# A change to a kernel

A Trainium2 kernel in raw Bass. Each change is traced through the code before it is run; then its result is given, and at the end why.

## The inputs

From the reference program:

~~~python
D_MODEL = 1024
BATCH = 1
SEQ = 1024
DEPTH = 1
DEC_BATCH = 8
DEC_SEQ = 1
PAST_LEN = 8192
PAGE_SIZE = 128
GLA_HEADS = 4
GLA_DV = D_MODEL // GLA_HEADS
GLA_DK = GLA_DV // 2
GLA_GATE_RANK = 16
GLA_TAU = 16.0
GLA_QK = GLA_HEADS * GLA_DK
GLA_V = GLA_HEADS * GLA_DV
ML_HEADS = 4
ML_DH = D_MODEL // ML_HEADS
ML_W = ML_HEADS * ML_DH
CONV_W = 4
CHUNK = 64
PEER_HEADS = 8
PEER_DQ = 256
N_KEYS = 128
N_EXPERTS = N_KEYS * N_KEYS
PEER_TOPK = 16
TOKEN_BLOCK = 256
EPS = 1e-6
SPLITS = (GLA_QK, GLA_QK, GLA_V, GLA_V, GLA_GATE_RANK,
          ML_W, ML_W, ML_W, ML_HEADS, ML_HEADS, ML_W,
          D_MODEL, D_MODEL)
N_IN = (2 * GLA_QK + 2 * GLA_V + GLA_GATE_RANK + 4 * ML_W + 2 * ML_HEADS + 2 * D_MODEL)
kernel_name = "gla_mlstm_peer_hybrid_step"
_drawn_inputs = setup_inputs
def setup_inputs(seed: int = 0) -> dict:
    key = jax.random.key(seed)
    ks = jax.random.split(key, 24)
    nrm = jax.random.normal
    f32 = jnp.float32
    d = D_MODEL
    inp = {}
    inp['x_prompt'] = nrm(ks[0], (BATCH, SEQ, d), f32)
    inp['x_sample'] = nrm(ks[1], (DEC_BATCH, DEC_SEQ, d), f32)
    inp['state_gla'] = 0.3 * nrm(ks[2], (DEPTH, DEC_BATCH, GLA_HEADS, GLA_DK, GLA_DV), f32)
    inp['state_mlstm_c'] = 0.3 * nrm(ks[3], (DEPTH, DEC_BATCH, ML_HEADS, ML_DH, ML_DH), f32)
    inp['state_mlstm_n'] = 0.3 * nrm(ks[4], (DEPTH, DEC_BATCH, ML_HEADS, ML_DH), f32)
    inp['state_mlstm_m'] = nrm(ks[5], (DEPTH, DEC_BATCH, ML_HEADS), f32)
    inp['state_conv'] = nrm(ks[6], (DEPTH, DEC_BATCH, CONV_W - 1, 2 * ML_W), f32)
    inp['norm1_g'] = 1.0 + 0.02 * nrm(ks[7], (DEPTH, d), f32)
    inp['w_in'] = nrm(ks[8], (DEPTH, d, N_IN), f32) * d ** -0.5
    inp['gla_w2'] = nrm(ks[9], (DEPTH, GLA_GATE_RANK, GLA_QK), f32) * GLA_GATE_RANK ** -0.5
    inp['gla_b2'] = 0.1 * nrm(ks[10], (DEPTH, GLA_QK), f32)
    inp['gla_norm_g'] = 1.0 + 0.02 * nrm(ks[11], (DEPTH, GLA_V), f32)
    inp['conv_w'] = nrm(ks[12], (DEPTH, CONV_W, 2 * ML_W), f32) * CONV_W ** -0.5
    inp['conv_b'] = 0.02 * nrm(ks[13], (DEPTH, 2 * ML_W), f32)
    inp['ml_i_b'] = 0.1 * nrm(ks[14], (DEPTH, ML_HEADS), f32)
    inp['ml_f_b'] = (jnp.linspace(3.0, 6.0, ML_HEADS, dtype=f32)[None, :]
                     + 0.1 * nrm(ks[15], (DEPTH, ML_HEADS), f32))
    inp['ml_norm_g'] = 1.0 + 0.02 * nrm(ks[16], (DEPTH, ML_W), f32)
    inp['w_out'] = nrm(ks[17], (DEPTH, d, d), f32) * d ** -0.5
    inp['norm2_g'] = 1.0 + 0.02 * nrm(ks[18], (DEPTH, d), f32)
    inp['peer_wq'] = nrm(ks[19], (DEPTH, d, PEER_HEADS * PEER_DQ), f32) * d ** -0.5
    inp['peer_subkeys'] = nrm(ks[20], (DEPTH, 2, N_KEYS, PEER_DQ // 2), f32) * (PEER_DQ // 2) ** -0.5
    inp['peer_u'] = nrm(ks[21], (DEPTH, N_EXPERTS, d), f32) * d ** -0.5
    inp['peer_v'] = nrm(ks[22], (DEPTH, N_EXPERTS, d), f32) * PEER_HEADS ** -0.5
    inp['final_g'] = 1.0 + 0.02 * nrm(ks[23], (d,), f32)
    return inp
def setup_inputs(seed=0):
    import zlib
    import numpy as np
    out = dict(_drawn_inputs(seed))
    spreads = {}
    factors = {'gla_norm_g': 43.977, 'ml_norm_g': 48.198, 'final_g': 24.081, 'norm2_g': 13.971}
    for name, (base, spread) in spreads.items():
        noise = np.random.default_rng([zlib.crc32(name.encode()), seed]).standard_normal(out[name].shape)
        drawn = base * np.exp(spread * noise) if base else spread * noise
        out[name] = jnp.asarray(drawn.astype(out[name].dtype))
    for name, factor in factors.items():
        out[name] = (out[name] * factor).astype(out[name].dtype)
    return out
~~~

## The kernel

This version passes the check below. Parts that the changes do not touch are left out, as marked.

~~~python
from contextlib import ExitStack
import concourse.bass as bass
from concourse import mybir
F32 = mybir.dt.float32
U32 = mybir.dt.uint32
I32 = mybir.dt.int32
ALU = mybir.AluOpType
ACT = mybir.ActivationFunctionType
AX_X = mybir.AxisListType.X
P = 128
D = 1024
T = 1024
NS = 8
# ... lines 14 to 17 left out
CHUNKS = T // P
TAU = 16.0
EPS = 1e-6
CONV = 4
MLW = 1024
# ... lines 23 to 26 left out
PH = 8
NK = 128
TOPK = 16
SLOTS = PH * TOPK
# ... lines 31 to 33 left out
class Chain:
    def __init__(self, eng, sem, per_step=0, mark=None):
        self.eng, self.sem, self.per_step, self.mark = eng, sem, per_step, mark
        self.base, self.count = 0, 0
    def step(self, n):
# ... lines 39 to 56 left out
    for turn in range(3):
        chain(eng.tensor_scalar(u, y, v, y, ALU.mult, ALU.mult))
        chain(eng.tensor_scalar(u, u, -0.5, 1.5, ALU.mult, ALU.add))
        last = eng.tensor_scalar(y, y, u, None, ALU.mult)
# ... lines 61 to 67 left out
    for turn in range(3):
# ... lines 69 to 71 left out
        last = eng.tensor_tensor(y, y, u, ALU.mult)
# ... lines 73 to 75 left out
def norm1_and_gates(nc, io, res):
    used = []
    with ExitStack() as ctx:
        def sb(name, shape, dt=F32):
            return ctx.enter_context(nc.sbuf_tensor("a_" + name, shape, dt))
        def psum(name, shape):
            return ctx.enter_context(nc.psum_tensor("a_" + name, shape, F32))
        def sem(name):
            used.append(nc.alloc_semaphore(name=name))
            return used[-1]
        x = sb("x", [P, 2, D])
        squares = sb("squares", [P, D])
# ... lines 88 to 111 left out
        rows = sb("rows", [P, P])
# ... lines 113 to 121 left out
        squares_done = sem("a_squares_done")
# ... lines 123 to 143 left out
        w_in = io["w_in"].rearrange("(k p) n -> p k n", p=P)
# ... lines 145 to 155 left out
        def _(pool):
            ident, mask = res["ident"], res["upper"]
            nc.gpsimd.memset(ident[:], 0.0).then_inc(ident_done, 1)
# ... lines 159 to 174 left out
        def _(sp):
# ... lines 176 to 178 left out
            sp.dma_start(w_lr[:], w_in[:, :, C_LR:C_LR + RANK]).then_inc(params_loaded, 16)
            sp.dma_start(w_if[:], w_in[:, :, C_BI:C_BI + 2 * HEADS]).then_inc(params_loaded, 16)
# ... lines 181 to 212 left out
        def _(act):
# ... lines 214 to 218 left out
            def square(chunk):
                n, b, r, turn = chunk
                act.wait_ge(x_loaded[b], 16 * (turn + 1))
                nc.scalar.activation(squares[0:r, :], x[0:r, b, :], ACT.Square,
                                     accum_out=stat[0:r, b, 0:1]).then_inc(squares_done, 1)
# ... lines 224 to 261 left out
        def _(pe):
            ident = res["ident"]
# ... lines 264 to 274 left out
            def gates(chunk, ahead):
# ... lines 276 to 292 left out
                nc.tensor.transpose(rT_ps[0:w, :], rows[:, 0:w], ident[:]).then_inc(rT_done, 1)
            chunks(pe, transpose_x, gates)
        @block.vector
        def _(dve):
# ... lines 297 to 305 left out
            def root(chunk):
                n, b, w, turn = chunk
                norm_chain.step(n)
                dve.wait_ge(squares_done, done(n + 1))
                rsqrt_mean(norm_chain, nc.vector, stat[0:w, b], D).then_inc(rstd_done, 1)
# ... lines 311 to 377 left out
GROUPS = (((C_AQ, DK), (C_AK, DK), (C_AV, DV)), ((C_BQ, DV), (C_BK, DV)), ((C_AG, DV), (C_GA, DV)),
          ((C_BO, DV), (C_GB, DV)), ((C_BV, DV),))
NG = len(GROUPS)
WIDTH = [sum(w for _, w in g) for g in GROUPS]
SUB = 32
NSUB = P // SUB
# ... lines 384 to 399 left out
def mixer(nc, io, res):
    with ExitStack() as ctx:
        def sb(name, shape, dt=F32):
            return ctx.enter_context(nc.sbuf_tensor("b_" + name, shape, dt))
        def psum(name, shape):
            return ctx.enter_context(nc.psum_tensor("b_" + name, shape, F32))
        def sem(name):
            sems.append(nc.alloc_semaphore(name=name))
            return sems[-1]
# ... lines 409 to 433 left out
        cbuf = sb("cbuf", [P, 2, 4, CONV - 1 + P])
# ... lines 435 to 481 left out
        pj = [psum(f"pj{i}", [P, 512]) for i in range(2)]
# ... lines 483 to 497 left out
        proj_done = [sem(f"b_proj_done{g}") for g in range(NG)]
        evac_done = [sem(f"b_evac_done{g}") for g in range(NG)]
        exp_done = [sem(f"b_exp_done{g}") for g in range(NG)]
# ... lines 501 to 512 left out
        y_done = sem("b_y_done")
# ... lines 514 to 518 left out
        squares_done = sem("b_squares_done")
# ... lines 520 to 527 left out
        s_proj_done = [sem(f"b_s_proj_done{g}") for g in range(NG)]
        s_evac_done = [sem(f"b_s_evac_done{g}") for g in range(NG)]
# ... lines 530 to 570 left out
        def _(sp):
# ... lines 572 to 585 left out
            def step(h, c, b, ahead):
                n = h * C0 + c
                if ahead:
                    sp.wait_ge(proj_done[NG - 1], done(n + 1))
# ... lines 590 to 601 left out
            def load_sample(h):
                for a in range(2):
                    cols = bass.ds(a * MLW + h * DV, DV)
                    to = slice(a * DV, (a + 1) * DV)
                    sp.dma_start(s_hist[:, :, to], io["state_conv"][:, :, cols]).then_inc(s_loaded, 16)
                    sp.dma_start(s_taps[:, 0:CONV, to], io["conv_w"][:, cols].partition_broadcast(NS))\
                        .then_inc(s_loaded, 16)
                    sp.dma_start(s_taps[:, CONV, to], io["conv_b"][cols].partition_broadcast(NS)).then_inc(s_loaded, 16)
# ... lines 610 to 622 left out
            def store_sample(h):
# ... lines 624 to 633 left out
                for a in range(2):
                    cols = bass.ds(a * MLW + h * DV, DV)
                    to = slice(a * DV, (a + 1) * DV)
                    sp.dma_start(io["s_conv"][:, 0:CONV - 2, cols], s_hist[:, 1:, to]).then_inc(s_stored, 16)
                    sp.dma_start(io["s_conv"][:, CONV - 2, cols], s_bqk[:, to]).then_inc(s_stored, 16)
            def load_head(h):
                sp.wait_ge(proj_done[NG - 1], done(h * C0))
# ... lines 641 to 675 left out
        def _(pe):
            ident = res["ident"]
# ... lines 678 to 695 left out
            def step(h, c, b, turn, turn1, first_head=None, next_head=None):
# ... lines 697 to 813 left out
        def _(act):
# ... lines 815 to 827 left out
            def evacuate(g, n, b, turn):
                act.wait_ge(proj_done[g], done(n + 1))
                if g == 0:
                    act.wait_ge(s3_done, done(n - 1))
                    nc.scalar.activation(qkv[:, b, :], pj[0][:], ACT.Copy).then_inc(evac_done[0], 1)
                elif g == 1:
                    act.wait_ge(t1_done, done(n - 1))
                    nc.scalar.activation(bqk[:, b, :], pj[1][:], ACT.Copy).then_inc(evac_done[1], 1)
                elif g == 2:
                    act.wait_ge(evac_done[2], done(n))
                    logistic(0, n, eA[:], pj[0][:]).then_inc(exp_done[2], 1)
                elif g == 3:
                    act.wait_ge(gateB_done, done(n))
                    logistic(1, n, eB[:], pj[1][:]).then_inc(evac_done[3], 1)
                else:
                    act.wait_ge(s3_done, done(n))
                    nc.scalar.activation(v1[:, 0:DV], pj[0][:, 0:DV], ACT.Copy).then_inc(evac_done[4], 1)
            def step(h, c, b, turn, ahead):
# ... lines 846 to 859 left out
                act.wait_ge(y_done, done(n + 1))
# ... lines 861 to 875 left out
                nc.scalar.activation(sq[:, 1, :], num[:, 0:DV], ACT.Square, scale=den[:, 2:3], accum_out=stat[:, 0, 1:2])\
                    .then_inc(squares_done, 1)
# ... lines 878 to 885 left out
            with act.Fori(0, HEADS) as h:
                turn = h * (C0 // 2)
                act.wait_ge(s_proj_done[0], done(h + 1))
                nc.scalar.activation(s_qkv[:], pj[0][0:NS, :], ACT.Copy).then_inc(s_evac_done[0], 1)
                act.wait_ge(s_proj_done[1], done(h + 1))
                act.wait_ge(s_stored, 128 * h + 128)
                nc.scalar.activation(s_bqk[:], pj[1][0:NS, :], ACT.Copy).then_inc(s_evac_done[1], 1)
# ... lines 893 to 896 left out
                nc.scalar.activation(s_eA, pj[0][0:NS, :], ACT.Exp, scale=-1.0).then_inc(s_exp_done, 1)
                act.wait_ge(s_proj_done[3], done(h + 1))
                act.wait_ge(gateB_done, done(h * C0))
                nc.scalar.activation(s_eB, pj[1][0:NS, :], ACT.Exp, scale=-1.0).then_inc(s_evac_done[3], 1)
                act.wait_ge(s_proj_done[4], done(h + 1))
                nc.scalar.activation(s_v[:], pj[0][0:NS, 0:DV], ACT.Copy).then_inc(s_evac_done[4], 1)
# ... lines 903 to 919 left out
        def _(dve):
            ident = res["ident"]
# ... lines 922 to 935 left out
            def gate_a(n, h, b):
# ... lines 937 to 940 left out
                nc.vector.tensor_tensor(gateA[:, b, :], pj[0][:, 0:DV], gtmp[:], ALU.mult).then_inc(evac_done[2], 1)
# ... lines 942 to 952 left out
            def step(h, c, b, turn, ahead):
# ... lines 954 to 972 left out
                nc.vector.tensor_copy(cbuf[:, b, :, 0:CONV - 1], cbuf[:, 1 - b, :, P:]).then_inc(cbuf_done, 1)
# ... lines 974 to 990 left out
                last.then_inc(y_done, 1)
# ... lines 992 to 1015 left out
                dve.wait_ge(squares_done, done(n + 1))
# ... lines 1017 to 1120 left out
            with dve.Fori(0, HEADS) as h:
# ... lines 1122 to 1138 left out
                with dve.Fori(0, C0 // 2 - 1) as j:
                    step(h, 2 * j, 0, turn + j, True)
                    step(h, 2 * j + 1, 1, turn + j, True)
                step(h, C0 - 2, 0, turn + C0 // 2 - 1, True)
                step(h, C0 - 1, 1, turn + C0 // 2 - 1, False)
    nc.clear_and_free_semaphores(sems)
    nc.all_engine_barrier()
# ... lines 1146 to 1156 stand in the diff
        eng.wait_ge(sem, count)
def place(m):
    return m // C1, C0 + m % C1, m % 2
COST = {"out": 3.6, "norm2": 4.5, "hT": 2.4, "q": 3.6, "qT": 0.8, "sc": 0.8, "best": 2.4, "sums": 2.2, "pick": 2.6,
        "softmax": 1.0, "idxT": 0.5, "p": 3.6, "gate": 2.0, "pre": 2.5, "t1": 1.5, "powers": 1.2, "conv": 1.0,
        "kq": 1.8, "tap": 1.2, "ev": 0.7, "y": 1.2, "ey": 0.7, "qk": 3.0, "s2": 3.0, "s2e": 1.2, "att": 1.5, "s3": 3.2,
        "num": 1.3, "squares2": 1.0, "cst": 1.3, "mix": 4.5, "s4": 0.8, "mT": 0.5, "pause": 30.0}
def begin_items(n):
    order = [("tile_in", n, 0)] + [("search_in", n, 0)] if n in (0, C0) else [("tile_in", n, 0)]
    if n == C0:
        order += [("pause", n, 0)]
    return order + [("out", n, k) for k in range(4)] + [("norm2", n, 0), ("x2_out", n, 0)]
def search_items(n, after_head, ending):
    order = [("hT", n, 0)]
# ... lines 1171 to 1187 left out
    return order
def prepare_items(n, ending=()):
# ... lines 1190 to 1197 stand in the diff
            order += [("gate", 0, g)]
    order += [("chunk_in", 2, 0)]
    for m in range(STEPS):
        x = m + 1
        def project(g):
            if x == STEPS:
                return []
            more = [("w_in", x // C1 + 1, g)] if x % C1 == C1 - 1 and x + 1 < STEPS else []
            if g == NG - 1 and x + 2 < STEPS:
                more += [("chunk_in", x + 2, 0)]
            return [("p", x, 2 * g), ("p", x, 2 * g + 1)] + more
        def ahead(*items):
# ... lines 1210 to 1219 stand in the diff
        order += [("mix", m, 0)] + ahead(("ev", x, 3)) + [("s4", m, 0)] + ahead(("ev", x, 4))
        order += [("mT", m, 0), ("mix_out", m, 0)]
        if m + 2 < STEPS:
            order += [("gates_in", m + 2, 0)]
        if last:
            order += [("state_out", m // C1, 0)]
            if m + 1 < STEPS:
                order += [("state_in", m // C1 + 1, 0)]
        order += ahead(("gate", x, 3))
        if x < STEPS and x % C1 == C1 - 1 and x + 1 < STEPS:
            order += [("gain_in", x // C1 + 1, 0)]
    return order
# ... lines 1232 to 1251 stand in the diff
                slot.append(("v", i, o))
            k = o + V_LAG if i >= 0 else o + EARLY
            if i + 1 < CHUNKS and k < SLOTS:
                slot.append(("u", i + 1, k))
            slots.append(slot)
        lead = [[("u", i + 2, k)] for k in range(V_LAG)] if i + 2 < CHUNKS else [[]] * V_LAG
        n = i + 1
        ends = []
# ... lines 1260 to 1271 stand in the diff
def merged_schedule():
    def early_rows(hd):
# ... lines 1274 to 1277 left out
    order = with_rows_in(begin_items(0), 0) + search_items(0, early_rows, [])
# ... lines 1279 to 1284 left out
    spans = [(with_rows_in(chain(range(1, C0)), 1), SLOTS - 64, 2 * SLOTS - 20),
             (mixer_items(), 2 * SLOTS - 20, C0 * SLOTS - 64),
# ... lines 1287 to 1292 left out
    for items, lo, hi in spans:
        cost = [COST.get(what, 0.0) for what, n, k in items]
        done_cost, total = 0.0, sum(cost)
# ... lines 1296 to 1304 left out
def merged(nc, io, res):
    with ExitStack() as ctx:
        def sb(name, shape, dt=F32):
            return ctx.enter_context(nc.sbuf_tensor("c_" + name, shape, dt))
        def psum(name, shape):
            return ctx.enter_context(nc.psum_tensor("c_" + name, shape, F32))
        def sem(name):
            return ctx.enter_context(nc.semaphore("c_" + name))
        weights = res["weights"]
        extra = sb("extra", [P, EXTRA])
# ... lines 1315 to 1354 left out
        cbuf = take(4 * (CONV - 1 + P)).rearrange("p (k t) -> p k t", k=4)
# ... lines 1356 to 1365 left out
        statB = take(8).rearrange("p (a b) -> p a b", a=4)
        comb = take(1)
# ... lines 1368 to 1375 stand in the diff
        yt = sb("yt", [P, D])
        Z = sb("Z", [P, ZT * SUB + SUB])
# ... lines 1378 to 1396 left out
        fstat = sb("fstat", [P, 4])
# ... lines 1398 to 1403 left out
        pj = [psum(f"pj{i}", [P, 512]) for i in range(2)]
# ... lines 1405 to 1407 left out
        acc = [psum(f"acc{i}", [P, 512]) for i in range(2)]
        pk = psum("pk", [P, 512])
# ... lines 1410 to 1414 left out
        x_loaded = sem("x_loaded")
        x2_stored = sem("x2_stored")
# ... lines 1417 to 1422 stand in the diff
        zeros_done = sem("zeros_done")
# ... lines 1424 to 1429 left out
        hT_copied = sem("hT_copied")
# ... lines 1431 to 1442 left out
        v_loaded = [sem(f"v_loaded{i}") for i in range(RV)]
        u_used = sem("u_used")
        v_used = sem("v_used")
# ... lines 1446 to 1448 left out
        fill_done = sem("fill_done")
        gelu_s_done = sem("gelu_s_done")
        w_sel_done = sem("w_sel_done")
        residual_done = sem("residual_done")
        squares_done = sem("squares_done")
        y_done = sem("y_done")
        y_stored = sem("y_stored")
# ... lines 1456 to 1464 left out
        w_loaded = [sem(f"w_loaded{g_}") for g_ in range(NG)]
# ... lines 1466 to 1471 stand in the diff
        proj_done = [sem(f"proj_done{g_}") for g_ in range(NG)]
        evac_done = [sem(f"evac_done{g_}") for g_ in range(NG)]
# ... lines 1474 to 1486 left out
        yconv_done = sem("yconv_done")
# ... lines 1488 to 1499 left out
        ident = res["ident"]
        order = merged_schedule()
        u_turn = {(n, k): at for at, (what, n, k) in
                  enumerate([item for item in order if item[0] in ("u", "us")])}
        v_turn = {(n, k): at for at, (what, n, k) in
                  enumerate([item for item in order if item[0] in ("v", "vs")])}
        f_turn = {n: at for at, (what, n, k) in enumerate([item for item in order if item[0] == "final"])}
        def rows_of(n):
            return P if n < CHUNKS else NS
# ... lines 1509 to 1514 left out
        def _(sp):
            def search_in(n):
                if n:
                    sp.wait_ge(mT_done, STEPS)
                    sp.wait_ge(mix_stored, 16 * STEPS)
# ... lines 1520 to 1523 left out
                else:
                    for c in range(2):
                        sp.dma_start(vb[:, c, 0:DK], io["peer_subkeys"][c]).then_inc(keys_loaded, 16)
                    sp.dma_start(fg[:], io["final_g"].partition_broadcast(P)).then_inc(fg_loaded, 16)
                sp.dma_start(g2, io["norm2_g"].partition_broadcast(P)).then_inc(params_loaded, 16)
                sp.dma_start(wq_b, io["peer_wq"].rearrange("(k p) n -> p k n", p=P)[:, 5:KT, :]).then_inc(wq_loaded, 16)
            def tile_in(n):
                after(sp, x2_stored, 16 * n)
                after(sp, out_done, n)
# ... lines 1533 to 1538 left out
            def x2_out(n, rows):
                sp.wait_ge(h2_done, n + 1)
                sp.dma_start(res["x2_d"][n, 0:rows], x2[0:rows]).then_inc(x2_stored, 16)
                sp.dma_start(res["h2_d"][n, 0:rows], h2p[0:rows]).then_inc(h2_stored, 16)
            def h2_in(n):
                sp.wait_ge(h2_stored, 16 * n + 16)
# ... lines 1545 to 1560 stand in the diff
                sp.wait_ge(h2_stored, 16 * CHUNKS + 16)
                sp.wait_ge(u_used, u_turn[CHUNKS - 2, SLOTS - 1] + 1)
                for to in places:
                    sp.dma_start(h2[to, 0, :], res["h2_d"][CHUNKS, 0:NS]).then_inc(rows_loaded, 16)
                sp.wait_ge(idx_done, CHUNKS * PH + PH)
                for k, to in enumerate(places):
                    sp.dma_start(idx_r[to, :], idx[0:NS, slot, :, k]).then_inc(places_loaded, 16)
                sp.wait_ge(g_done, CHUNKS + 1)
                for k, to in enumerate(places):
                    sp.dma_start(g_r[to, :], g[0:NS, slot].rearrange("p (h k) -> p h k", h=PH)[:, :, k])\
# ... lines 1571 to 1584 left out
            def chunk_in(x):
                h, c, b = place(x)
                if x >= 2:
                    sp.wait_ge(proj_done[NG - 1], x - 1)
# ... lines 1589 to 1594 left out
            def weights_in(h, group):
                after(sp, proj_done[group], h * C1)
                at = 0
                for first, width in GROUPS[group]:
                    sp.dma_start(w[group][:, :, at:at + width],
                                 io["w_in"].rearrange("(k p) n -> p k n", p=P)
                                 [:, :, first + h * width:first + (h + 1) * width]).then_inc(w_loaded[group], 16)
                    at += width
            def gates_in(m):
# ... lines 1604 to 1606 left out
                sp.dma_start(mb[:, b, :], res["m_d"][h, c * P:(c + 1) * P].partition_broadcast(P)).then_inc(m_loaded[b], 16)
                sp.dma_start(dcy[:, b, :], res["decay_d"][c, :, h * P:(h + 1) * P]).then_inc(m_loaded[b], 16)
# ... lines 1609 to 1618 stand in the diff
                sp.dma_start(io["p_c"][h].rearrange("(t p) v -> p t v", p=P), C[:, :, 0:DV]).then_inc(state_stored, 16)
                sp.dma_start(io["p_n"][h].rearrange("(t p) -> p t", p=P),
                             C[:, :, DV:DV + 1].rearrange("p t a -> p (t a)")).then_inc(state_stored, 16)
            def conv_out(m):
                h = m // C1
# ... lines 1624 to 1631 left out
            for what, n, k in order:
# ... lines 1633 to 1636 left out
                elif what == "x2_out":
                    x2_out(n, rows_of(n))
# ... lines 1639 to 1645 stand in the diff
                    spread_sample()
                elif what == "mixer_in":
# ... lines 1648 to 1652 left out
                elif what == "w_in":
                    weights_in(n, k)
                elif what == "gates_in":
                    gates_in(n)
                elif what == "state_in":
# ... lines 1658 to 1668 stand in the diff
            nc.gpsimd.memset(Z[:], 0.0).then_inc(zeros_done, 1)
            def gather(out, table, at, loaded):
                nc.gpsimd.indirect_dma_start(out=out, out_offset=None, in_=io[table],
                                             in_offset=bass.IndirectOffsetOnAxis(ap=at, axis=0)).then_inc(loaded, 16)
            for what, n, k in order:
                if what == "u":
                    turn, b = u_turn[n, k], n % RING
                    if k % TOPK == 0:
                        pool.wait_ge(idx_done, n * PH + k // TOPK + 1)
                    after(pool, u_used, turn - RU + 1)
                    gather(ub[:, turn % RU, :], "peer_u", idx[:, b, k // TOPK, k % TOPK:k % TOPK + 1],
                           u_loaded[turn % RU])
                elif what == "v":
                    turn, t = v_turn[n, k], token(k)
# ... lines 1683 to 1698 left out
        def _(pe):
            for what, n, k in order:
                rows, b, hh = rows_of(n), n % 2, n * PH + k
                if what == "out":
                    half, part = k // 2, k % 2
# ... lines 1704 to 1726 left out
                elif what == "q":
# ... lines 1728 to 1731 left out
                    pe.wait_ge(hT_copied, n + 1)
# ... lines 1733 to 1739 left out
                elif what == "qT":
                    pe.wait_ge(q_copied, hh + 1)
                    after(pe, qT_copied, hh)
                    after(pe, idxT_copied, min(n, CHUNKS))
                    for c in range(2):
                        last = nc.tensor.matmul(pY[:, c * P:c * P + rows], qs[0:rows, c * DK:(c + 1) * DK],
                                                ident[0:rows, 0:rows], start=True, stop=True)
                    last.then_inc(qT_done, 1)
                elif what == "sc":
                    pe.wait_ge(qT_copied, hh + 1)
                    after(pe, scores_used, hh)
# ... lines 1751 to 1754 left out
                elif what == "idxT":
                    pe.wait_ge(idx_done, n * PH + PH)
                    pe.wait_ge(qT_copied, n * PH + PH)
# ... lines 1758 to 1776 stand in the diff
                    if part == 0:
                        pe.wait_ge(h_loaded[b], 16 * (n // 2) + 16)
# ... lines 1779 to 1781 left out
                        else:
                            after(pe, evac_done[4 - g_], n)
                    for kt in range(4 * part, 4 * part + 4):
                        last = nc.tensor.matmul(pj[g_ % 2][:, 0:WIDTH[g_]], hc[:, b, kt, :], w[g_][:, kt, :],
                                                start=(kt == 0), stop=(kt == KT - 1))
                    if part == 1:
                        last.then_inc(proj_done[g_], 1)
                elif what == "t1":
                    pe.wait_ge(evac_done[0], n + 1)
                    pe.wait_ge(evac_done[1], n + 1)
                    after(pe, mT_done, n)
                    after(pe, mix_done, n)
                    for t in range(4):
                        nc.tensor.transpose(pW[:, t * P:(t + 1) * P], bqk[:, t * P:(t + 1) * P], ident[:])
                    for t in range(2):
                        last = nc.tensor.transpose(pY[:, t * P:(t + 1) * P], qkv[:, b, t * DK:(t + 1) * DK], ident[:])
# ... lines 1798 to 1804 stand in the diff
                                         qI[:, i * SUB:(i + 1) * SUB], start=True, stop=True)
                    nc.tensor.transpose(pW[:, 2 * P:3 * P], kI[:, NSUB, :], ident[:])
                    for t in range(2):
                        nc.tensor.matmul(pY[:, 384:512], qkT[:, 2 + t, :], qkT[:, t, :], start=(t == 0), stop=(t == 1))
                    for t in range(2):
                        nc.tensor.transpose(pW[:, t * P:(t + 1) * P], qkT[:, 2 + t, :], ident[:])
# ... lines 1811 to 1829 left out
                elif what == "s4":
                    pe.wait_ge(mix_done, n + 1)
                    for t in range(2):
# ... lines 1833 to 1861 stand in the diff
            act.wait_ge(zeros_done, 1)
            act_chain = Chain(act, act_order)
            def logistic(to, of):
                act_chain(nc.scalar.activation(to, of, ACT.Exp, scale=-1.0))
                act_chain(nc.scalar.activation(to, to, ACT.Ln, bias=1.0))
                return nc.scalar.activation(to, to, ACT.Exp, scale=-1.0)
            for what, n, k in order:
                rows, b, hh = rows_of(n), n % 2, n * PH + k
                if what == "hT":
# ... lines 1871 to 1880 left out
                    last.then_inc(hT_copied, 1)
# ... lines 1882 to 1908 left out
                elif what == "ey":
                    act.wait_ge(yconv_done, n + 1)
                    logistic(ey, y).then_inc(ey_done, 1)
                elif what == "ev":
                    act.wait_ge(proj_done[k], n + 1)
                    if k == 0:
                        after(act, s3_done, n - 1)
                        nc.scalar.activation(qkv[:, b, :], pj[0][:], ACT.Copy).then_inc(evac_done[0], 1)
                    elif k == 1:
                        after(act, t1_done, n)
                        after(act, conv_stored, 32 * (n // C1))
                        nc.scalar.activation(bqk, pj[1][:], ACT.Copy).then_inc(evac_done[1], 1)
                    elif k == 2:
                        after(act, gateB_done, n)
                        logistic(eA, pj[0][:]).then_inc(gate_in_done, 1)
                    elif k == 3:
                        act.wait_ge(evac_done[2], n + 1)
                        logistic(eA, pj[1][:]).then_inc(evac_done[3], 1)
                    else:
                        after(act, s3_done, n)
                        nc.scalar.activation(v1[:, 0:DV], pj[0][:, 0:DV], ACT.Copy).then_inc(evac_done[4], 1)
# ... lines 1930 to 1943 left out
                elif what == "mT":
                    act.wait_ge(s4_done, n + 1)
                    after(act, mix_stored, 16 * n)
# ... lines 1947 to 1951 left out
                elif what == "gelu":
                    act.wait_ge(u_used, u_turn[n, SLOTS - 1] + 1)
                    after(act, w_done, n)
# ... lines 1955 to 1976 stand in the diff
                    heads = slice(k * PH // 2, (k + 1) * PH // 2)
                    act.wait_ge(u_used, u_turn[n, (k + 1) * PH // 2 - 1] + 1)
                    nc.scalar.activation(a_r[:, heads], a_r[:, heads], ACT.Gelu).then_inc(gelu_s_done, 1)
        @block.vector
        def _(dve):
# ... lines 1982 to 1987 left out
            nc.vector.tensor_reduce(sel[:], ident[:].rearrange("p (k t) -> p t k", t=NS), AX_X, ALU.add)\
# ... lines 1989 to 1992 left out
            def norm2(n, b, rows):
# ... lines 1994 to 1998 left out
                for half in range(2):
                    cols = slice(half * 512, (half + 1) * 512)
# ... lines 2001 to 2063 left out
            def before_step(m):
# ... lines 2065 to 2069 left out
                nc.vector.tensor_copy(refs[:, 0:NSUB], dcy[:, b, SUB // 2 - 1::SUB])
                step_chain(nc.vector.tensor_copy(refs[:, NSUB:], dcy[:, b, P - 1:P]))
                nc.vector.tensor_tensor(dif[:, 0:NSUB + 1, :], bc(refs, 2, P), bc(dcy[:, b, :], 1, NSUB + 1), ALU.subtract)
                step_chain(nc.vector.tensor_tensor(dif[:, NSUB + 1, :].rearrange("p (i t) -> p i t", i=NSUB),
                                                   dcy[:, b, :].rearrange("p (i t) -> p i t", i=NSUB),
                                                   bc(refs[:, 0:NSUB], 2, SUB), ALU.subtract))
                nc.vector.tensor_scalar(dif_flat, dif_flat, TAU * CLAMP, None, ALU.min).then_inc(dif_done, 1)
                nc.vector.tensor_scalar(pw, mb[:, b, :], gate_of(c, h, 0), 0.0, ALU.subtract, ALU.max)\
                    .then_inc(pw_in_done, 1)
# ... lines 2079 to 2085 stand in the diff
                dve.wait_ge(dif_exp_done, m + 1)
                dve.wait_ge(e0_done, m + 1)
                nc.vector.scalar_tensor_tensor(out=qI, in0=pY[:, 0:P], scalar=GLA_SCALE, in1=dif[:, NSUB + 1, :],
# ... lines 2089 to 2091 left out
                nc.vector.tensor_tensor(kI, bc(pY[:, P:2 * P], 1, NSUB + 1), dif[:, 0:NSUB + 1, :], ALU.mult)
# ... lines 2093 to 2106 left out
            def gate(x, g_):
# ... lines 2108 to 2114 left out
                if g_ == 2:
                    nc.vector.tensor_tensor(gateA[:, b, :], pj[0][:, 0:DV], gtmp, ALU.mult).then_inc(evac_done[2], 1)
# ... lines 2117 to 2135 left out
            def mix_heads(m):
# ... lines 2137 to 2141 left out
                after(dve, s4_done, m)
# ... lines 2143 to 2149 left out
            def final_norm(n, rows):
                chain = final_chain
                dve.wait_ge(fg_loaded, 16)
# ... lines 2153 to 2165 stand in the diff
                    norm2(n, b, rows)
                elif what == "best":
# ... lines 2168 to 2177 left out
                elif what == "u":
                    turn = u_turn[n, k]
# ... lines 2180 to 2182 left out
                    nc.vector.tensor_tensor_reduce(ub[:, turn % RU, :], ub[:, turn % RU, :], h2[:, b, :], 1.0, 0.0,
                                                   ALU.mult, ALU.add, a[:, b, k:k + 1]).then_inc(u_used, 1)
                elif what == "weigh":
# ... lines 2186 to 2191 stand in the diff
                    turn = u_turn[n, k]
                    if k == 0:
                        dve.wait_ge(rows_loaded, 32 * TOPK)
                    dve.wait_ge(u_loaded[turn % RU], 16 * (turn // RU) + 16)
                    nc.vector.tensor_tensor_reduce(ub[:, turn % RU, :], ub[:, turn % RU, :], h2[:, 0, :],
                                                   1.0, 0.0, ALU.mult, ALU.add, a_r[:, k:k + 1]).then_inc(u_used, 1)
# ... lines 2198 to 2210 left out
                elif what == "y":
# ... lines 2212 to 2219 left out
                    else:
                        last.then_inc(yconv_done, 1)
# ... lines 2222 to 2233 left out
def build(nc, io):
    with ExitStack() as ctx:
        ctx.enter_context(nc.allow_non_contiguous_dma(reason="small vectors laid over partitions"))
        def sb(name, shape, dt=F32):
            return ctx.enter_context(nc.sbuf_tensor(name, shape, dt))
        def dram(name, shape):
            return nc.dram_tensor(name, shape, F32, kind="Internal").ap()
        res = {
            "ident": sb("ident", [P, P]),
# ... lines 2243 to 2253 left out
            "w_loaded": [ctx.enter_context(nc.semaphore(f"w_loaded{g}")) for g in range(NG)],
# ... lines 2255 to 2284 left out
    arrays, io = {}, {}
# ... lines 2286 to 2289 left out
        io[name] = nc.dram_tensor(f"in_{name}", a.shape, _mybir.dt.from_np(a.dtype), kind="ExternalInput").ap()
    for name, shape in _OUTS.items():
        io[name] = nc.dram_tensor(f"out_{name}", shape, _mybir.dt.float32, kind="ExternalOutput").ap()
# ... lines 2293 to 2296 left out
~~~

## The check

Each version is built for the chip and then run in the instruction-level simulator with its race detector on. The run must end, and the outputs must be finite and agree with the reference within bounds. A version can fail by a data race, a semaphore race, a deadlock, NaN or inf, wrong values, a read of memory that it has not written, or a refusal by the build. The simulator fills memory that was never written with NaN and refuses most reads of bytes that still belong to an earlier tile.

## Change 1, to the kernel above

~~~diff
--- before.py
+++ after.py
@@ -1146,11 +1146,11 @@
 C1 = CHUNKS - C0
 STEPS = HEADS * C1
 RU = 4
-RV = 5
+RV = 7
 V_LAG = 4
 TILES = CHUNKS + 1
 RING = 5
-ZT = 64
+ZT = 32
 EXTRA = 13200
 def after(eng, sem, count):
     if count > 0:
@@ -1190,8 +1190,8 @@
     return begin_items(n) + search_items(n, lambda hd: [], list(ending))
 def mixer_items():
     order = [("mixer_in", 0, 0)] + [("chunk_in", x, 0) for x in range(2)] + [("gain_in", 0, 0)]
-    order += [("w_in", 0, g) for g in range(NG)] + [("gates_in", x, 0) for x in range(2)] + [("state_in", 0, 0)]
-    order += [("pause", 0, 0)]
+    order += [("w_in", 0, g) for g in range(NG)] + [("gates_in", x, 0) for x in range(2)] + [("state_in", 0, 0), ("tail_in", 0, 0)]
+    order += [("pause", 0, 0)] * 2
     for g in range(NG):
         order += [("p", 0, 2 * g), ("p", 0, 2 * g + 1), ("ev", 0, g)]
         if g in (2, 3):
@@ -1210,10 +1210,12 @@
             return list(items) if x < STEPS else []
         last = m % C1 == C1 - 1
         order += [("pre", m, 0), ("t1", m, 0)]
-        if last:
-            order += [("conv_out", m, 0)]
         order += [("powers", m, 0)] + project(0) + [("conv", m, 0), ("kq", m, 0), ("tap", m, 0)] + ahead(("ev", x, 0))
         order += project(1) + [("y", m, j) for j in range(1, CONV)] + [("ey", m, 0)] + ahead(("ev", x, 1))
+        if x < STEPS and x % C1 == C1 - 1:
+            order += [("conv_out", x, 0)]
+        if last and x < STEPS:
+            order += [("tail_in", x // C1, 0)]
         order += project(2) + [("qk", m, 0), ("s2", m, 0)] + ahead(("ev", x, 2))
         order += project(3) + [("s2e", m, 0), ("att", m, 0)] + ahead(("gate", x, 2))
         order += [("s3", m, 0), ("num", m, 0), ("squares2", m, 0), ("cst", m, 0)] + project(4)
@@ -1232,20 +1234,22 @@
 def rows_items():
     slots = []
     for i in range(-1, CHUNKS):
-        extra = {20: [("xr_in", i + 1, 0)]}
+        extra = {20: [("xr_in", i, 0)] if i >= 0 else []}
         if i >= 0:
-            extra[36], extra[68] = [("fill", i, 2)], [("fill", i, 3)]
+            for part in range(2, 8):
+                extra.setdefault(16 * part - 10, []).append(("fill", i, part))
         if 0 <= i < C0 - 2:
             extra[60] = [("h2_in", i + 2, 0)]
         if i == CHUNKS - 1:
-            extra[2] = [("spread", CHUNKS, 0)]
-            extra[38] = [("start", CHUNKS, 0)]
+            extra[2] = [("spread", CHUNKS, 0), ("xr_in", CHUNKS, 0)]
             for h in range(PH):
                 extra.setdefault(40 + 4 * h, []).append(("us", CHUNKS, h))
                 extra.setdefault(84 + 4 * h, []).append(("vs", CHUNKS, h))
             extra[58] = [("gelu_s", CHUNKS, 0), ("weigh_s", CHUNKS, 0)]
             extra[74] = [("gelu_s", CHUNKS, 1), ("weigh_s", CHUNKS, 1)]
-            extra[122] = [("squares", CHUNKS, 0), ("final", CHUNKS, 0), ("store_y", CHUNKS, 0)]
+            extra.setdefault(120, []).append(("sum", CHUNKS, 0))
+            extra.setdefault(121, []).append(("squares", CHUNKS, 0))
+            extra.setdefault(124, []).extend([("final", CHUNKS, 0), ("store_y", CHUNKS, 0)])
         for o in range(SLOTS):
             slot = list(extra.get(o, []))
             if i >= 0:
@@ -1260,12 +1264,12 @@
         if n < CHUNKS:
             ends += [("gelu", n, 0)] + lead[0] + [("weigh", n, 0)] + lead[1] + [("wT", n, 0)]
         if i >= 0:
-            ends += [("squares", i, 0)]
+            ends += [("sum", i, 0), ("squares", i, 0)]
         ends += lead[2]
         if i >= 0:
             ends += [("final", i, 0), ("store_y", i, 0)]
         if n < CHUNKS:
-            ends += [("fill", n, 0), ("fill", n, 1), ("start", n, 0)] + lead[3]
+            ends += [("fill", n, 0), ("fill", n, 1)] + lead[3]
         slots[-1] += ends
     return slots
 EARLY = 3 * (PH - 1)
@@ -1368,8 +1372,8 @@
         mixA, mix = take(DV), take(DV)
         mixT = take(2 * P).rearrange("p (k t) -> p k t", k=2)
         subT = sb("subT", [P, 2, NK])
-        xr = sb("xr", [P, D])
         h2 = sb("h2", [P, 2, D])
+        ys = h2[0:NS, 1, :]
         fg = sb("fg", [P, D])
         ub = sb("ub", [P, RU, D])
         vb = sb("vb", [P, RV, D])
@@ -1417,6 +1421,9 @@
         h2_stored = sem("h2_stored")
         h2_loaded = [sem(f"h2_loaded{b}") for b in range(2)]
         xr_loaded = sem("xr_loaded")
+        xs_loaded = sem("xs_loaded")
+        ys_stored = sem("ys_stored")
+        sum_done = sem("sum_done")
         fg_loaded = sem("fg_loaded")
         mT_loaded = sem("mT_loaded")
         consts_done = sem("consts_done")
@@ -1466,6 +1473,7 @@
         taps_loaded = sem("taps_loaded")
         gains_loaded = sem("gains_loaded")
         state_loaded = sem("state_loaded")
+        tail_loaded = sem("tail_loaded")
         state_stored = sem("state_stored")
         conv_stored = sem("conv_stored")
         mix_stored = sem("mix_stored")
@@ -1545,16 +1553,20 @@
                 if n >= 2:
                     sp.wait_ge(u_used, u_turn[n - 2, SLOTS - 1] + 1)
                 sp.dma_start(h2[:, n % 2, :], res["h2_d"][n]).then_inc(h2_loaded[n % 2], 16)
-            def xr_in(n, rows):
+            def xr_in(n):
                 sp.wait_ge(x2_stored, 16 * n + 16)
-                after(sp, residual_done, n)
-                sp.dma_start(xr[0:rows], res["x2_d"][n, 0:rows]).then_inc(xr_loaded, 16)
+                if n < CHUNKS:
+                    after(sp, y_stored, 16 * n)
+                    sp.dma_start(yt[:], res["x2_d"][n]).then_inc(xr_loaded, 16)
+                else:
+                    sp.wait_ge(u_used, u_turn[CHUNKS - 1, SLOTS - 1] + 1)
+                    sp.dma_start(ys, res["x2_d"][n, 0:NS]).then_inc(xs_loaded, 16)
             def store_y(n):
                 sp.wait_ge(y_done, f_turn[n] + 1)
                 if n < CHUNKS:
                     sp.dma_start(io["y_prompt"][n * P:(n + 1) * P], yt[:]).then_inc(y_stored, 16)
                 else:
-                    sp.dma_start(io["y_sample"], yt[0:NS, :]).then_inc(y_stored, 16)
+                    sp.dma_start(io["y_sample"], ys).then_inc(ys_stored, 16)
             def spread_sample():
                 slot = CHUNKS % RING
                 places = [slice(k * NS, (k + 1) * NS) for k in range(TOPK)]
@@ -1609,10 +1621,11 @@
                 sp.dma_start(fcb[:, b, :], res["fc_d"][h, c:c + 1].partition_broadcast(P)).then_inc(m_loaded[b], 16)
             def state_in(h):
                 after(sp, state_stored, 48 * h)
-                after(sp, yconv_done, h * C1)
                 sp.dma_start(S, res["S_d"][h]).then_inc(state_loaded, 16)
                 sp.dma_start(C.rearrange("p t n -> p (t n)"), res["C_d"][h]).then_inc(state_loaded, 16)
-                sp.dma_start(cbuf[:, :, P:], res["tail_d"][h].rearrange("p (k j) -> p k j", k=4)).then_inc(state_loaded, 16)
+            def tail_in(h):
+                after(sp, yconv_done, h * C1)
+                sp.dma_start(cbuf[:, :, P:], res["tail_d"][h].rearrange("p (k j) -> p k j", k=4)).then_inc(tail_loaded, 16)
             def state_out(h):
                 sp.wait_ge(state_done, h * C1 + C1)
                 sp.dma_start(io["p_gla"][h], S).then_inc(state_stored, 16)
@@ -1639,7 +1652,7 @@
                 elif what == "h2_in":
                     h2_in(n)
                 elif what == "xr_in":
-                    xr_in(n, rows_of(n))
+                    xr_in(n)
                 elif what == "store_y":
                     store_y(n)
                 elif what == "spread":
@@ -1658,11 +1671,14 @@
                     state_in(n)
                 elif what == "state_out":
                     state_out(n)
+                elif what == "tail_in":
+                    tail_in(n)
                 elif what == "conv_out":
                     conv_out(n)
                 elif what == "mix_out":
                     mix_out(n)
-            sp.wait_ge(y_stored, 16 * (CHUNKS + 1))
+            sp.wait_ge(y_stored, 16 * CHUNKS)
+            sp.wait_ge(ys_stored, 16)
         @block.gpsimd
         def _(pool):
             nc.gpsimd.iota(iota_i[:], [[1, TOPK]], base=0, channel_multiplier=0).then_inc(consts_done, 1)
@@ -1758,19 +1774,8 @@
                     nc.tensor.transpose(pY[:, 3 * P:4 * P], idxf[:], ident[:]).then_inc(idxT_done, 1)
                 elif what == "wT":
                     pe.wait_ge(w_done, n + 1)
-                    after(pe, fill_done, 4 * n)
+                    after(pe, fill_done, 8 * n)
                     nc.tensor.transpose(pk[:, 0:P], weight[:], ident[:]).then_inc(wT_done, 1)
-                elif what == "start":
-                    pe.wait_ge(xr_loaded, 16 * n + 16)
-                    if n < CHUNKS:
-                        after(pe, y_done, n)
-                    else:
-                        pe.wait_ge(hT_copied, n + 1)
-                    for half in range(2):
-                        to = acc[half][:] if n < CHUNKS else pj[half][0:NS, :]
-                        last = nc.tensor.matmul(to, ident[0:rows, 0:rows],
-                                                xr[0:rows, half * 512:(half + 1) * 512], start=True, stop=False)
-                    last.then_inc(residual_done, 1)
                 elif what == "p":
                     g_, part = k // 2, k % 2
                     h, c, b = place(n)
@@ -1798,7 +1803,7 @@
                     last.then_inc(t1_done, 1)
                 elif what == "s2":
                     pe.wait_ge(s2_ready, n + 1)
-                    pe.wait_ge(state_loaded, 48 * (n // C1) + 48)
+                    pe.wait_ge(state_loaded, 32 * (n // C1) + 32)
                     for i in range(NSUB):
                         m_ = (i + 1) * SUB
                         nc.tensor.matmul(pY[0:m_, 256 + i * SUB:256 + (i + 1) * SUB], kI[:, i, 0:m_],
@@ -1833,29 +1838,33 @@
                         last = nc.tensor.transpose(pW[:, t * P:(t + 1) * P], mix[:, t * P:(t + 1) * P], ident[:])
                     last.then_inc(s4_done, 1)
                 elif what == "v":
-                    if k % 2 == 0:
+                    if k % 2 < 1:
                         continue
-                    if k % SUB == 1:
-                        pe.wait_ge(fill_done, 4 * n + k // SUB + 1)
+                    if k % (ZT // 2) == 1:
+                        pe.wait_ge(fill_done, 8 * n + k // (ZT // 2) + 1)
+                    if k == 1:
+                        after(pe, squares_done, f_turn[n])
                     for half in range(2):
-                        for o in (k - 1, k):
+                        for o in range(k - 1, k + 1):
                             turn, s, j, at = v_turn[n, o], o // NSUB, o % NSUB, o % ZT
                             if half == 0:
                                 pe.wait_ge(v_loaded[turn % RV], 16 * (turn // RV) + 16)
                             lo = at * SUB + SUB - 1 - s
                             last = nc.tensor.matmul(acc[half][j * SUB:(j + 1) * SUB, :], Z[:, lo:lo + SUB],
                                                     vb[:, turn % RV, half * 512:(half + 1) * 512],
-                                                    start=False, stop=(s == SUB - 1), tile_position=(0, j * SUB))
+                                                    start=(s == 0), stop=(s == SUB - 1), tile_position=(0, j * SUB))
                             if half == 1:
                                 last.then_inc(v_used, 1)
                 elif what == "vs":
                     turn = v_turn[n, k]
+                    if k == 0:
+                        pe.wait_ge(hT_copied, n + 1)
                     pe.wait_ge(w_sel_done, 1 + k // (PH // 2))
                     pe.wait_ge(v_loaded[turn % RV], 16 * (turn // RV) + 16)
                     for half in range(2):
                         last = nc.tensor.matmul(pj[half][0:NS, :], w_sel[:, k, :],
                                                 vb[:, turn % RV, half * 512:(half + 1) * 512],
-                                                start=False, stop=(k == PH - 1))
+                                                start=(k == 0), stop=(k == PH - 1))
                     last.then_inc(v_used, 1)
         @block.scalar
         def _(act):
@@ -1955,22 +1964,20 @@
                     nc.scalar.activation(ga[:], a[:, b, :], ACT.Gelu).then_inc(gelu_done, 1)
                 elif what == "fill":
                     act.wait_ge(wT_done, n + 1)
-                    if 4 * n + k >= 2:
-                        old, quarter = divmod(4 * n + k - 2, 4)
-                        act.wait_ge(v_used, v_turn[old, quarter * SUB + SUB - 1] + 1)
-                    part = SUB // NSUB
+                    if 8 * n + k >= 2:
+                        old, part = divmod(8 * n + k - 2, 8)
+                        act.wait_ge(v_used, v_turn[old, (part + 1) * ZT // 2 - 1] + 1)
+                    span, step = ZT // 2 * SUB, ZT // 2 // NSUB
                     nc.scalar.activation(
-                        Z[:, (k % 2) * SUB * SUB:(k % 2 + 1) * SUB * SUB]
-                        .rearrange("p (s j c) -> p j s c", j=NSUB, c=SUB)[:, :, :, SUB - 1],
-                        pk[:, 0:P].rearrange("p (j s) -> p j s", j=NSUB)[:, :, part * k:part * (k + 1)],
+                        Z[:, (k % 2) * span:(k % 2 + 1) * span].rearrange("p (s j c) -> p j s c", j=NSUB, c=SUB)[:, :, :, SUB - 1],
+                        pk[:, 0:P].rearrange("p (j s) -> p j s", j=NSUB)[:, :, step * k:step * (k + 1)],
                         ACT.Copy).then_inc(fill_done, 1)
                 elif what == "squares":
-                    turn = v_turn[n, SLOTS - 1 if n < CHUNKS else PH - 1]
-                    act.wait_ge(v_used, turn + 1)
-                    after(act, y_stored, 16 * f_turn[n])
+                    act.wait_ge(sum_done, f_turn[n] + 1)
+                    total = yt if n < CHUNKS else ys
                     for half in range(2):
-                        of = acc[half][:] if n < CHUNKS else pj[half][0:NS, :]
-                        last = nc.scalar.activation(yt[0:rows, half * 512:(half + 1) * 512], of,
+                        dead = acc[half][:] if n < CHUNKS else pj[half][0:NS, :]
+                        last = nc.scalar.activation(dead, total[0:rows, half * 512:(half + 1) * 512],
                                                     ACT.Square, accum_out=fin[0:rows, half:half + 1])
                     last.then_inc(squares_done, 1)
                 elif what == "gelu_s":
@@ -2079,7 +2086,7 @@
             def convolve_in(m):
                 dve.wait_ge(t1_done, m + 1)
                 if m % C1 == 0:
-                    dve.wait_ge(state_loaded, 48 * (m // C1) + 48)
+                    dve.wait_ge(tail_loaded, 16 * (m // C1) + 16)
                 step_chain(nc.vector.tensor_copy(cbuf[:, :, 0:CONV - 1], cbuf[:, :, P:]))
                 nc.vector.tensor_copy(cbuf[:, :, CONV - 1:], pW[:].rearrange("p (k t) -> p k t", k=4)).then_inc(cbuf_done, 1)
             def decayed(m):
@@ -2153,13 +2160,21 @@
                 dve.wait_ge(squares_done, f_turn[n] + 1)
                 chain(nc.vector.tensor_tensor(fstat[0:rows, 0:1], fin[0:rows, 0:1], fin[0:rows, 1:2], ALU.add))
                 chain(rsqrt_mean(chain, nc.vector, fstat[0:rows], D))
+                total = yt if n < CHUNKS else ys
+                nc.vector.scalar_tensor_tensor(out=total[0:rows, :], in0=total[0:rows, :], scalar=fstat[0:rows, 2:3],
+                                               in1=fg[0:rows, :], op0=ALU.mult, op1=ALU.mult).then_inc(y_done, 1)
+            def residual(n, rows):
+                dve.wait_ge(v_used, v_turn[n, SLOTS - 1 if n < CHUNKS else PH - 1] + 1)
+                if n < CHUNKS:
+                    dve.wait_ge(xr_loaded, 16 * n + 16)
+                else:
+                    dve.wait_ge(xs_loaded, 16)
+                total = yt if n < CHUNKS else ys
                 for half in range(2):
                     cols = slice(half * 512, (half + 1) * 512)
                     of = acc[half][:] if n < CHUNKS else pj[half][0:NS, :]
-                    last = nc.vector.scalar_tensor_tensor(out=yt[0:rows, cols], in0=of,
-                                                          scalar=fstat[0:rows, 2:3], in1=fg[0:rows, cols],
-                                                          op0=ALU.mult, op1=ALU.mult)
-                last.then_inc(y_done, 1)
+                    last = nc.vector.tensor_tensor(total[0:rows, cols], total[0:rows, cols], of, ALU.add)
+                last.then_inc(sum_done, 1)
             for what, n, k in order:
                 rows, b = rows_of(n), n % 2
                 if what == "norm2":
@@ -2186,6 +2201,8 @@
                     dve.wait_ge(gelu_done, n + 1)
                     after(dve, wT_done, n)
                     nc.vector.tensor_tensor(weight[:], ga[:], g[:, n % RING, :], ALU.mult).then_inc(w_done, 1)
+                elif what == "sum":
+                    residual(n, rows)
                 elif what == "final":
                     final_norm(n, rows)
                 elif what == "us":
~~~

### Trace

1. The diff, hunk by hunk.
 - Constants: `RV` 5 to 7 (buffer `vb`, `v_loaded`), `ZT` 64 to 32 (buffer `Z`).
 - `mixer_items`: `tail_in` added, `pause` doubled, `conv_out` moved after `ev(x,1)`.
 - `rows_items`: `xr_in` of tile i at slot 20; `fill` parts 2 to 7; new `sum`; `start` removed; the sample's `sum`, `squares` and `final` at slots 120, 121 and 124.
 - Buffers: `xr` removed; `ys = h2[0:NS, 1, :]`. Semaphores added: `xs_loaded`, `ys_stored`, `sum_done`, `tail_loaded`.
 - SP: `xr_in` loads `yt` or `ys`; `store_y`; `tail_in` split from `state_in`; end waits.
 - PE: `start` removed; `wT` waits 8n; `s2` waits 32 per head; `v` has `start=(s == 0)` and a `squares_done` wait; `vs` has an `hT_copied` wait.
 - ACT: `fill` in eighths; `squares` reads `yt` or `ys` and writes `acc` or `pj`.
 - DVE: `convolve_in` waits on `tail_loaded`; `residual` is new; `final_norm` scales in place.

2. Space. `vb` gains 2 × 4096 = 8192 B per partition. `Z` goes from 2080 to 1056 floats, which saves 4096 B, and `xr` saves 4096 B. The net is 0 B, so space closes.

3. Do the eighths of `Z` address correctly? `span` is 16 × 32 = 512 floats and `step` is 4, so the rearranged half has s = 4, j = 4, c = 32, matching `pk` columns 4k to 4k+3 of each j. For o = 127, s = 31 and at = 31, so `lo` = 992 and the window ends at 1024. For o = 31, s = 7, `lo` = 1016 and the end is 1048, below 1056. The nonzero column at·32+31 falls at index s. The window of at = 15 reaches column 542 − s at most, below the other half's first data column 543.

4. Are the halves handed over? Fill part 2 waits for `v_turn[n, 15] + 1`, and sits at slot 22. At k = 33 PE waits for `8 * n + 2 + 1`, which that fill supplies. Parts 3 to 7 sit at 38, 54, 70, 86 and 102, and their readers start at 48, 64, 80, 96 and 112. Parts 0 and 1 of the next tile wait for parts 6 and 7 of the old one. `wT` waits for 8n fills. This closes. The dict slots 22 to 102 do not meet the plain assignments at 2, 58, 60 and 74.

5. Does accumulation start correctly without `start`? For o = 0 to 3, s is 0 and j runs 0 to 3; each `start=True` matmul writes 32 partitions × 512 columns. The Trainium skill's PSUM page says `first_mm` clears the bank on the quadrants written, so the four quadrants are independent. All of `acc` is overwritten, and `residual` later adds x2. `vs` starts at k = 0 on `pj[half][0:NS]`, one group per bank. Values close.

6. Does `yt` have owners in order? SP waits `y_stored` ≥ 16n before loading x2 into `yt`; only prompt stores increment it now, so the count is exact. DVE waits `xr_loaded`, adds, and increments `sum_done`; ACT waits `sum_done` ≥ `f_turn[n] + 1`; DVE scales after `squares_done`; SP stores after `y_done`. For `ys`, SP waits `u_turn[CHUNKS - 1, SLOTS - 1] + 1`, after which `us` reads only `h2[:, 0, :]`. Tile 7's `u` items end in slot 123 of i = 6, before slot 2 of i = 7. This closes.

7. Does `acc` have an order between the ACT dump and the next tile's matmuls? The new line is `if k == 1: after(pe, squares_done, f_turn[n])`. `f_turn` numbers the `final` items in schedule order. For i = 0 to 6 each `final` i stands at the end of its tile, so `f_turn[n] = n`. Tile 0 has count 0 and no wait. Tile 3 waits for 3 increments, from `squares` 0, 1 and 2, all earlier. These close.

8. What is `f_turn[7]`? In i = 7 (`CHUNKS` = 1024 // 128 = 8) slot 124 holds `("final", CHUNKS, 0)`, while `final` 7 is among the `ends` appended to slot 127. So `f_turn[8]` = 7 and `f_turn[7]` = 8. At `v(7, 1)`, in slot 1, PE waits for `squares_done` ≥ 8.

9. Who supplies the eighth increment? Tiles 0 to 6 give seven. The next `squares` is the sample's, in slot 121 of i = 7. ACT there waits `sum_done` ≥ `f_turn[8] + 1` = 8. That increment comes from `sum` of the sample, where DVE waits `v_used` ≥ `v_turn[8, 7] + 1`. The needed `vs` items stand at slots 84 to 112, on PE, behind `v(7, 1)`. PE takes the items in program order, so it never reaches them while it waits.

10. Could some other increment meet the wait? `final_norm` waits `squares_done` ≥ `f_turn[n] + 1`, which makes sense only if one increment belongs to each final. The ACT lines of `squares2` are left out, but a sharing of this semaphore would contradict that count. The removed `start` waited `after(pe, y_done, n)`, with n and not `f_turn[n]`, so it asked for 7 at tile 7. The cycle stands: PE `v(7,1)` → ACT `squares` 8 → DVE `sum` 8 → PE `vs`.

11. The mixer moves. `conv_out` of x follows `ev(x,1)`, and the next head's `ev` 1 waits `conv_stored` 32 per head, so it stays earlier in order. `tail_in` of the next head waits `yconv_done` ≥ m+1, supplied by the `y` items just before it; `convolve_in` waits 16 per head. `state_loaded` falls to two DMAs of 16, which matches the wait of 32. The waits inside `conv_out` are left out. No printed line fails here.

12. Weighing. Buffers, values and fills hold. The wait at `v(7, 1)` asks for an increment that can only come after later work of the same engine, on every schedule. Nothing printed fails before tile 7, so the forecast is a run that hangs with PE, ACT and DVE waiting on each other.

Verdict before the run: it deadlocks (chance of passing: 4 in 100).

### Result

The version deadlocked.

~~~text
DeadlockException: Deadlock detected!
simulate(): machine quiescent with 18 timeline(s) still parked — deadlock:
  core 0 I-12012: parked on SemWait { wait: SyncWait { sync_type: semaphore, id: 154, ant_name: Some("c_v_used"), wait_mode: sem_ge_imm, wait_value: Some(897), wait_reg: None }, receive_overhead_ns: 8 }
  core 0 I-18465: parked on SemWait { wait: SyncWait { sync_type: semaphore, id: 162, ant_name: Some("c_squares_done"), wait_mode: sem_ge_imm, wait_value: Some(8), wait_reg: None }, receive_overhead_ns: 12 }
  core 0 I-20478: parked on SemWait { wait: SyncWait { sync_type: semaphore, id: 154, ant_name: Some("c_v_used"), wait_mode: sem_ge_imm, wait_value: Some(912), wait_reg: None }, receive_overhead_ns: 8 }
  core 0 I-27763: parked on SemWait { wait: SyncWait { sync_type: semaphore, id: 142, ant_name: Some("c_u_loaded0"), wait_mode: sem_ge_imm, wait_value: Some(4112), wait_reg: None }, receive_overhead_ns: 7 }
[cut]
~~~

## Trying a fix

Steps 8 to 10 found it: `c_squares_done` ≥ 8 is PE at `v(7, 1)`, since `f_turn[7]` is 8. `c_v_used` 912 is ACT's tile 7 `fill` part 2, and `c_u_loaded0` 4112 is DVE's first `us`. Only squares 0 to 6 must precede, so the count is n.

~~~diff
--- before.py
+++ after.py
@@ -1844,5 +1844,5 @@
                         pe.wait_ge(fill_done, 8 * n + k // (ZT // 2) + 1)
                     if k == 1:
-                        after(pe, squares_done, f_turn[n])
+                        after(pe, squares_done, n)
                     for half in range(2):
                         for o in range(k - 1, k + 1):
~~~

The `v` items exist only for tiles 0 to 7, and the first n `squares` belong to tiles 0 to n - 1, so tile 7 waits for 7 and still follows the last dump into `acc`. The sample's eighth increment comes after that wait through `vs`, `sum` and `squares`. The other `f_turn` waits count in final order and hold. The risk is a race or wrong value in tile 7 or the sample's end that the hang hid. Chance of passing: 86 in 100.

The patched version passed the check.

The pass confirms that count n ends the hang and that the sample's tail and tile 7 finish with accepted values; the patched version was not run on a chip. The patch cures the fault: PE still waits until tile 6's `squares` has written `acc`. It adds no order, takes back no part of the change, and gives up no overlap that the change could have had. The printed `f_turn` waits in `squares`, `final_norm` and `store_y` follow the order of finals, so none needs mending.

## Why change 1 failed

The rule is the code's: an engine takes its items in order, so its wait may ask only for increments that do not need its own later items. `f_turn` counts finals in schedule order, which suits ACT, DVE and SP; the reuse of `acc` follows prompt tiles. Before the change `start` waited for `y_done` ≥ n. A chip would hang too: the Trainium skill's page on hangs names unsatisfiable waits as a cause.

The trace in hindsight. The forecast was right, by the right cause: steps 8 and 9 decided it. Step 4 is false in "their readers start at 48, 64, 80, 96 and 112": PE skips even k, so the reading items are k = 49, 65, 81, 97 and 113; its conclusion stands. Step 12's "PE, ACT and DVE waiting on each other" is inexact: ACT stops at tile 7's `fill` part 2 and DVE at the first `us`, before the sample's `squares` and `sum` are reached, and Pool is likely parked too. Step 10 inferred the left-out `squares2` lines; the parked wait fits that inference. Step 11 rested partly on the left-out `conv_out`; the pass of the patched version supports it in the simulator.

To carry over. When a count taken from schedule position (`f_turn[n]`) guards a buffer of one sequence, list that order to its last item: an item of another sequence inserted before it can make the wait demand an increment that depends on the waiter's own later work.
